# A change to a kernel

A Trainium2 kernel in Tile. Each change is traced through the code before it is run; then its result is given, and at the end why.

## The inputs

From the reference program:

~~~python
D_MODEL = 1024
BATCH = 1
SEQ = 1024
DEPTH = 1
DEC_BATCH = 8
DEC_SEQ = 8
PAST_LEN = 8192
PAGE_SIZE = 128
SGU_WIDTH = D_MODEL
SGU_GROUPS = 4
SGU_CHUNK = 128
MLSTM_WIDTH = D_MODEL
MLSTM_HEADS = 4
MLSTM_DK = MLSTM_WIDTH // MLSTM_HEADS
MLSTM_DV = MLSTM_WIDTH // MLSTM_HEADS
MLSTM_CHUNK = 128
POOL_WIDTH = D_MODEL
POOL_WINDOWS = (2, 4, 8, 16)
POOL_GROUPS = 4
POOL_BUF = 15
N_BRANCH = 3
EPS = 1e-6
IN_SIZES = (N_BRANCH * D_MODEL, SGU_WIDTH, SGU_WIDTH, SGU_WIDTH,
            MLSTM_WIDTH, MLSTM_WIDTH, MLSTM_WIDTH, MLSTM_WIDTH, MLSTM_WIDTH,
            MLSTM_HEADS, MLSTM_HEADS, POOL_WIDTH, POOL_WIDTH)
N_IN = sum(IN_SIZES)
kernel_name = "gated_sgu_mlstm_pool_decoder_step"
_first_inputs = setup_inputs
_narrow_inputs = setup_inputs
~~~

The reference program's inputs, by name, type and shape:

~~~text
x_prompt: float32 [1, 1024, 1024]
x_sample: float32 [8, 8, 1024]
c_prompt: float32 [1, 1024]
c_sample: float32 [8, 1024]
state_mlstm_C: float32 [1, 8, 4, 256, 256]
state_mlstm_n: float32 [1, 8, 4, 256]
state_mlstm_m: float32 [1, 8, 4]
state_pool: float32 [1, 8, 15, 1024]
w_mod: float32 [1, 1024, 3072]
b_mod: float32 [1, 3072]
norm_g: float32 [1, 1024]
w_in: float32 [1, 1024, 13320]
b_if: float32 [1, 8]
sgu_ln_g: float32 [1, 1024]
sgu_ln_b: float32 [1, 1024]
w_sgu: float32 [1, 4, 128, 128]
b_sgu: float32 [1, 4, 128]
mlstm_norm_g: float32 [1, 1024]
w_pool: float32 [1, 4, 256, 256]
pool_scale: float32 [1, 1024]
w_br_a: float32 [1, 1024, 1024]
w_br_b: float32 [1, 1024, 1024]
w_br_c: float32 [1, 1024, 1024]
w_out: float32 [1, 1024, 1024]
final_norm_g: float32 [1024]
~~~

## The kernel

This version passes the check below. Parts that the changes do not touch are left out, as marked.

~~~python
import numpy as np
import concourse.bacc as bacc
import concourse.bass as bass
import concourse.tile as tile
from concourse import mybir
from concourse.bass_utils import run_bass_kernel_spmd
F32 = mybir.dt.float32
F32R = mybir.dt.float32r
AF = mybir.ActivationFunctionType
ALU = mybir.AluOpType
PSUM = bass.MemoryType.PSUM
DRAM = bass.MemoryType.DRAM
D = 1024
TP = 1024
NB = 8
TS = 64
T = TP + TS
NH = 4
KT = 8
EPS = 1e-6
NEG = -1e30
GROUPS = ((0, 364), (364, 362), (726, 362))
WINDOWS = (2, 4, 8, 16)
PB = 15
SW = 1088
QK = 2
# ... lines 27 to 33 stand in the diff
    UNITS = 8
    def __init__(self, kb):
        self.kb = kb
        self.queue = []
        self.loads = []
        self.steps = []
        self.nload = 0
        self.nprep = 0
        self.live = 0
        self.units = 0
        self.ahead = 3
        self.defer = False
        self.pending = None
    def add(self, src, cols=256, seven=False):
        p = dict(src=src, cols=cols, seven=seven, u=[], raw={}, x=None)
        self.queue.append(p)
        n = len(self.loads)
        for q in range(4):
            self.loads.append((p, q))
        for j in range(7 if seven else 4):
            self.steps.append((p, j, n + ((1, 3, 3, 3, 4, 4, 4)[j] if seven else j + 1)))
        return p
    def raw(self, name):
        self.live += 1
        return self.kb.wraw.tile([128, 528], F32, tag="raw", name=self.kb.nm(name))
    def load(self):
        if self.nload >= len(self.loads):
            return
        p, q = self.loads[self.nload]
        t = p["raw"][q] = self.raw("raw")
# ... lines 64 to 66 left out
        else:
            c = p["cols"]
# ... lines 69 to 82 left out
    def step(self):
# ... lines 84 to 90 left out
        n = 512 if p["seven"] else 2 * p["cols"]
        V = kb.V
# ... lines 93 to 110 left out
        hi, lo = (kb.wsp.tile([128, 528], F32R, tag="u", name=kb.nm(x))[:, :n] for x in ("whi", "wlo"))
        kb.A.copy(hi, src)
# ... lines 113 to 126 left out
    def part(self, p, which, k, cols):
        c = p["cols"]
        o = (k % 2) * c
        return p["u"][k // 2][which][:, o + cols.start : o + cols.stop]
    def used(self, p):
        self.units -= len(p["u"])
class Builder:
    def __init__(self, tc, ins, outs):
# ... lines 135 to 138 left out
        self.V = tc.nc.vector
        self.A = tc.nc.scalar
        self.G = tc.nc.gpsimd
        self.PE = tc.nc.tensor
        self.S = tc.nc.sync
        self.side = []
        self.side2 = []
        self.banks = 0
        self.pace = 1
        self.owed = 0.0
        self.uid = 0
    def nm(self, s):
        self.uid += 1
        return f"{s}_{self.uid}"
    def slot(self, shape, dt=F32, name="s"):
        n = int(np.prod(shape[1:]))
        assert n <= SW, shape
        t = self.slots.tile([128, SW], dt, tag="s", name=self.nm(name))
# ... lines 157 to 162 left out
    def ps(self):
        return self.psum.tile([128, 512], F32, tag="ps", name=self.nm("ps"))
    def const(self, shape, name, dt=F32):
        return self.consts.tile(shape, dt, name=name)
    def cload(self, key, shape=None, src=None):
        src = self.i[key] if src is None else src
        t = self.const(list(shape or src.shape), "c_" + key)
        self.S.dma_start(t, src)
        return t
    def split(self, src, hi, lo):
        self.A.copy(hi, src)
        self.V.tensor_tensor(out=lo, in0=src, in1=hi.bitcast(F32), op=ALU.subtract)
# ... lines 175 to 179 left out
        self.G.tensor_tensor(out=y, in0=x, in1=self.mhalf[:p, :n], op=ALU.pow)
    def rsqrt_end(self, y, x, t):
        self.V.scalar_tensor_tensor(out=t, in0=y, scalar=-0.5, in1=x, op0=ALU.mult, op1=ALU.mult)
        self.V.tensor_tensor(out=t, in0=t, in1=y, op=ALU.mult)
        self.V.scalar_tensor_tensor(out=y, in0=t, scalar=1.5, in1=y, op0=ALU.add, op1=ALU.mult)
    def tick(self, n=1):
        self.advance(self.side2)
        self.owed += n
        while self.owed >= 1:
            self.owed -= 1
            self.advance(self.side)
# ... lines 191 to 198 left out
    def drain(self):
        while self.side or self.side2:
            self.advance(self.side)
# ... lines 202 to 210 left out
    def b_panel(self, panel, acts, evac, nk=KT, kouter=False, hook=None):
# ... lines 212 to 234 left out
        for u, (f, g) in enumerate(units):
            p = self.ps()
            for k in range(nk):
                mms(p, f, g, k)
                if k == nk // 2 - 1:
                    self.tick(self.pace / 2)
            evac(f, g, p[:, : GROUPS[g][1]])
            self.prep_some(panel, u, len(units))
            self.tick(self.pace / 2)
        self.st.used(panel)
    def a_panel(self, panel, acts, stack, evac, cols=256, order=range(9)):
        self.st.need(panel)
        part = self.st.part
        cs = slice(0, cols)
        for u, t in enumerate(order):
            p = self.ps()
            if t < 8:
                ts = slice(t * 128, t * 128 + 128)
                for k in range(KT):
                    ah, al = acts[k]
                    for j, (a, w) in enumerate(((ah, 0), (ah, 1), (al, 0))):
                        self.PE.matmul(p[:, :cols], a[:, ts], part(panel, w, k, cs),
                                       start=(k == 0 and j == 0), stop=(k == KT - 1 and j == 2))
                    if k == 3:
                        self.tick(self.pace / 2)
                evac(t, p[:, :cols])
            else:
                for k in range(KT):
                    for j in range(2):
                        self.PE.matmul(p[:, :cols], stack[:, k, :], part(panel, j, k, cs),
                                       start=(k == 0 and j == 0), stop=(k == KT - 1 and j == 1))
                r = self.tmp.tile([64, PW], F32, tag="smp", name=self.nm("smp"), bufs=2)
                self.A.copy(r[:, :cols], p[64:128, :cols])
                self.V.tensor_tensor(out=r[:, :cols], in0=r[:, :cols], in1=p[0:64, :cols], op=ALU.add)
                evac(t, r[:, :cols])
            self.prep_some(panel, u, 9)
            self.tick(self.pace / 2)
        self.st.used(panel)
    ORDER = (1, 5, 6, 7, 2, 3, 4)
    def seven(self, panel, B, evac, scale=None):
        V, A, PE, st = self.V, self.A, self.PE, self.st
        bank = {}
        for x, ns in (("p", (1, 2)), ("y", (5, 3)), ("x", (6,)), ("z", (7, 4))):
            t = self.pairs.tile([128, 2, 512], F32, tag=x, name=self.nm(x))
            for n in ns:
                bank[n] = t
        cut = lambda n: bank[n][:, :, :HT]
        def temp(name):
            return self.tmp.tile([128, 2 * HT], F32, tag="tt", name=self.nm(name), bufs=5).rearrange("p (g n) -> p g n", g=2)
# ... lines 284 to 288 left out
        for i, n in enumerate(self.ORDER):
# ... lines 290 to 300 left out
            if n == 1:
                u = temp("u")
                if scale is None:
                    A.copy(u, cut(1))
# ... lines 305 to 318 left out
                evac(0, 1, x)
            elif n == 4:
                add(u, u, 4)
                evac(1, 0, u)
            for _ in range(2):
                if st.units < st.UNITS and self.ahead(panel, i) < 6:
                    st.step()
            self.tick(self.pace)
    def ahead(self, panel, i):
        q = self.st.queue.index(panel)
        return len(panel["u"]) - i - 1 + (len(self.st.queue[q + 1]["u"]) if q + 1 < len(self.st.queue) else 0)
    def build(self):
        tc = self.tc
        with (
            tc.tile_pool(name="consts", bufs=1) as self.consts,
            tc.tile_pool(name="wraw", bufs=Stream.RAW) as self.wraw,
            tc.tile_pool(name="wsp", bufs=2 * Stream.UNITS) as self.wsp,
            tc.tile_pool(name="tmp", bufs=3) as self.tmp,
            tc.tile_pool(name="slots", bufs=34) as self.slots,
            tc.tile_pool(name="dram", bufs=1, space=DRAM) as self.dram,
        ):
            with tc.manual_schedule():
                self.body()
    def dtile(self, shape, name):
        return self.dram.tile(shape, F32, name=name)
    def body(self):
        i = self.i
        self.st = st = Stream(self)
        pan = {}
        for n in range(4):
# ... lines 349 to 355 stand in the diff
                pan[nm_, n] = st.add(src, 264 if g else 256)
        for n in range(MG7, 12):
            pan["mg", n] = st.add(i["w_in"][self.PANEL["mg"] + n])
        for x in (2, 0, 1):
            for n in range(4):
                pan["br", x, n] = st.add(i["w_br"][x * 4 + n])
        for n in range(4):
            pan["out", n] = st.add(i["w_out"][n])
        self.pan = pan
        self.qd = self.dtile([8, 128, T], "qd")
        self.kd = self.dtile([8, 128, T], "kd")
        self.vd = self.dtile([T, D], "vd")
        self.od = self.dtile([T, D], "od")
        self.zd = [self.dtile([128, T], f"zd{f}") for f in range(8)]
        self.uzd = self.dtile([8, 128, T], "uzd")
        self.vad = self.dtile([T, D], "vad")
        self.zcd = [self.dtile([128, T], f"zcd{f}") for f in range(8)]
        self.b12d = self.dtile([4, 2, 128, 2 * HT], "b12d")
        self.yd = {0: self.dtile([8, 128, T], "yd0"), 2: [self.dtile([128, T], f"yd2_{f}") for f in range(8)]}
        self.ybd = self.dtile([8, 128, T], "ybd")
        self.mgd = [self.dtile([128, T], f"mgd{f}") for f in range(24)]
        self.rowd = self.dtile([2, NH, T], "rowd")
        self.decd = self.dtile([NH, 16], "decd")
        self.gated = self.dtile([9, D], "gated")
        tc = self.tc
        with tc.tile_pool(name="psumA", bufs=8, space=PSUM) as self.psum:
            self.start()
        with tc.tile_pool(name="pairs", bufs=1, space=PSUM) as self.pairs:
            self.seven_panels()
        with tc.tile_pool(name="psumB", bufs=8, space=PSUM) as self.psum:
# ... lines 386 to 388 left out
    def start(self):
        i, V, A, G, PE, S = self.i, self.V, self.A, self.G, self.PE, self.S
        smp = slice(TP, T)
# ... lines 392 to 415 left out
        zero = self.zero = self.const([128, 64], "zero")
# ... lines 417 to 422 left out
        self.mhalf = self.const([128, 16], "mhalf")
        G.memset(self.mhalf, -0.5)
        ones = self.const([128, 1], "ones")
# ... lines 426 to 428 left out
        sc = self.const([128, KT, 9], "sc")
        A.activation(sc, cT, AF.Tanh, scale=0.5)
        V.scalar_tensor_tensor(out=sc, in0=sc, scalar=1.0, in1=cT, op0=ALU.add, op1=ALU.mult)
        V.tensor_scalar(sc, sc, 0.5, None, ALU.mult)
        A.copy(self.scs[:, :, 0:9], sc)
        V.tensor_tensor(out=self.scs[:, :, 32:41], in0=sc, in1=self.scs[:, :, 0:9].bitcast(F32), op=ALU.subtract)
        am = self.const([128, KT, 9], "am")
        sm = self.const([128, KT, 9], "sm")
        acc = []
        rs = self.const([128, 9], "rs")
        w0, w1 = self.pan["q", 0], self.pan["q", 1]
# ... lines 440 to 460 left out
        def mod_copy():
            n = nxt("mc")
            t = self.tmp.tile([64, PW], F32, tag="smp", name=self.nm("smp"), bufs=2)
            A.copy(t[:, :256], pmod[n][:64, :256])
# ... lines 465 to 489 left out
        def x_scale(on_act):
# ... lines 491 to 493 left out
            if on_act:
                A.activation(x[:, :TP], x[:, :TP], AF.Copy, scale=am[:, k, 0:1])
            else:
                V.tensor_scalar(x[:, :TP], x[:, :TP], am[:, k, 0:1], None, ALU.mult)
        def x_high():
            k = nxt("xh")
            hi = self.slot([128, T], F32R, name="xhi")
            A.copy(hi, xs[k])
# ... lines 502 to 523 left out
        def rms_sum():
# ... lines 525 to 528 left out
            ms = self.const([128, 9], "ms")
            rt = self.const([128, 9], "rt")
# ... lines 531 to 535 left out
        def rms_rows():
            rb.append(self.slot([128, T], name="rb"))
            for b in range(3):
# ... lines 539 to 545 left out
                A.copy(rb[0][:, b * 512 : b * 512 + n], p[:, :n])
        def h_scale(eng):
            x = xs[nxt("hs")]
            eng.tensor_tensor(out=x, in0=x, in1=rb[0], op=ALU.mult)
        def h_make():
# ... lines 551 to 555 left out
            A.activation(hh[:, :TP], x[:, :TP], AF.Identity, bias=sm[:, k, 0:1])
            A.copy(hh[:, smp], x[:, smp])
            V.scalar_tensor_tensor(out=hl[:, :TP], in0=x[:, :TP], scalar=sm[:, k, 0:1], in1=hh[:, :TP].bitcast(F32),
# ... lines 559 to 564 left out
        def shift_split():
            self.scs2 = self.slot([128, KT, 64], F32R, name="scs2")
            V.tensor_copy(self.scs2, zero.unsqueeze(1).to_broadcast([128, KT, 64]))
            A.copy(self.scs2[:, :, 0:9], sm)
            V.tensor_tensor(out=self.scs2[:, :, 32:41], in0=sm, in1=self.scs2[:, :, 0:9].bitcast(F32), op=ALU.subtract)
        def shift_mm():
# ... lines 571 to 576 left out
            t = self.tmp.tile([64, PW], F32, tag="smp", name=self.nm("smp"), bufs=2)
            A.copy(t[:, :256], p[:64, :256])
            turned.append(t)
        def shift_turn():
# ... lines 581 to 584 left out
            r = self.tmp.tile([128, 2, 9], F32, tag="sw", name=self.nm("sw"), bufs=2)
            V.tensor_copy(r, p[:, 0:32].rearrange("p (f x) -> p f x", x=16)[:, :, 0:9])
            sw.append(r)
        def raw_rows():
            r = [self.slot([128, T], name="row") for _ in range(2)]
            for u in range(6):
# ... lines 591 to 593 left out
                else:
                    A.copy(r[f][:, g0 : g0 + n], sums[-1][u][:, :n])
            rows.append(r)
        def finish_rows(n):
# ... lines 598 to 600 left out
            for f in range(2):
                r = rows[n][f]
                A.activation(r[:, :TP], r[:, :TP], AF.Identity, bias=sw[n][:, f, 0:1])
# ... lines 604 to 626 left out
        self.side = [finish_rows(0), finish_rows(1), self.gen_factors(0), self.gen_factors(1)]
# ... lines 628 to 630 left out
        self.pace = 2
        self.b_panel(self.pan["q", 2], self.h, self.evac_rows(2, self.qd))
        self.drain()
        def hook(k):
# ... lines 635 to 637 left out
            if k in (1, 3):
                self.side = [self.gen_factors(2 + k // 2)]
# ... lines 640 to 642 left out
        self.b_panel(self.pan["q", 3], self.h, self.evac_rows(3, self.qd), kouter=True, hook=hook)
        self.drain()
        self.pace = 1
    def gen_factors(self, j):
        V, A = self.V, self.A
# ... lines 648 to 657 left out
        V.tensor_tensor(out=a0, in0=a1, in1=a0, op=ALU.subtract)
        V.tensor_tensor(out=a1, in0=b1, in1=a1, op=ALU.subtract)
        V.tensor_tensor(out=b1, in0=b1, in1=a0, op=ALU.subtract)
        V.tensor_tensor(out=b0, in0=b0, in1=b1, op=ALU.subtract)
# ... lines 662 to 682 left out
    def seven_panels(self):
        V, A, G, S = self.V, self.A, self.G, self.S
        W = 2 * HT
        view = lambda t: t.rearrange("p (g n) -> p g n", g=2)
        for nm_, n in self.SEVEN:
            if nm_ != "za":
# ... lines 689 to 697 left out
            def evac(f, t, src, nm_=nm_):
                d = row(f, t)
                if nm_ == "k":
                    if (f, t) == (0, 0):
                        A.mul(d, src, 0.0625)
                    else:
                        A.copy(d, src)
                    done(self.kd, f)
                elif nm_ == "u":
                    A.activation(d, src, AF.Gelu_apprx_tanh)
                elif nm_ == "mg":
                    A.activation(d, src, AF.Tanh, scale=0.5)
                    done(self.mgd, f)
                else:
                    x = self.tmp.tile([128, W], F32, tag="tt", name=self.nm("ev"), bufs=5)
                    x = view(x) if nm_ == "za" else d
                    A.activation(x, src, AF.Tanh, scale=0.5)
                    V.scalar_tensor_tensor(out=x, in0=x, scalar=1.0, in1=src, op0=ALU.add, op1=ALU.mult)
                    if nm_ == "za":
                        V.tensor_tensor(out=d, in0=d, in1=x, op=ALU.mult)
                    done({"zb": self.zd, "zc": self.zcd, "za": self.uzd}[nm_], f)
            self.seven(self.pan[nm_, n], self.B, evac, 0.0625 if nm_ == "k" else None)
# ... lines 720 to 722 left out
        self.hs = self.slot([128, KT, 128], F32R, name="hstack")
        for k in (4, 5, 6, 7, 0, 1, 2, 3):
            hh, hl = self.h[k]
            A.copy(self.hs[:, k, 0:64], hh[:, TP:T].bitcast(F32))
            G.tensor_copy(self.hs[:, k, 64:128], hl[:, TP:T].bitcast(F32))
        self.B = None
    def evac_rows(self, n, dst, scale=None):
        st = {}
        def evac(f, g, ps):
# ... lines 732 to 734 left out
            if scale is None:
                self.A.copy(st[f][:, g0 : g0 + w], ps)
# ... lines 737 to 741 left out
    def gen_gate(self):
        i, V, S, PE = self.i, self.V, self.S, self.PE
        row = self.slot([9, D], name="gate")
        bm = self.slot([9, D], name="bgate")
        S.dma_start(bm, i["bmodg"].partition_broadcast(9))
        def load(n):
            if n == 4:
                return None
            w = []
            for j in range(2):
                raw = self.slot([128, 4, 256], name="wg")
                S.dma_start(raw, i["w_mod"][8 + n][:, j * 4 : j * 4 + 4, :])
                w.append([raw, None, None])
            return w
        nxt = load(0)
        yield
        for n in range(4):
            w = nxt
            for j in range(2):
                w[j][1:] = [self.slot([128, 4, 256], F32R, name="wgs") for _ in range(2)]
                self.split(*w[j])
                yield
            nxt = load(n + 1)
            yield
            p = self.ps()
            for k in range(KT):
                for j in (1, 2):
                    PE.matmul(p[:64, :256], self.scs[:, k, :], w[k // 4][j][:, k % 4, :],
                              start=(k == 0 and j == 1), stop=(k == KT - 1 and j == 2))
            r = row[:, n * 256 : n * 256 + 256]
            self.A.copy(r, p[32:41, :256])
            V.tensor_tensor(out=r, in0=r, in1=p[0:9, :256], op=ALU.add)
            V.tensor_tensor(out=r, in0=r, in1=bm[:, n * 256 : n * 256 + 256], op=ALU.add)
            yield
        V.tensor_scalar(row, row, 0.5, None, ALU.mult)
        self.G.dma_start(self.gated, row)
        self.scs = None
        yield
    def inputs_of_mixers(self):
        i, V, A, G, S = self.i, self.V, self.A, self.G, self.S
        self.w_sguT = self.slot([128, NH, 128], name="sgc")
        self.bsgu = self.slot([128, 8, 128], name="bsgu")
        S.dma_start(self.w_sguT, i["w_sguT"])
        self.w_sguS = self.cload("w_sguS")
        cm = self.slot([128, 128], name="keep")
        S.dma_start(cm, i["keep"])
        cms = self.slot([64, 64], name="keepS")
        S.dma_start(cms, i["keepS"])
        for j in range(2):
            S.dma_start(self.bsgu.rearrange("p (g j) t -> p g j t", j=2)[:, :, j, :], i["b_sgu"].partition_broadcast(128))
        self.maskp = self.cload("maskp")
        self.masks = self.cload("masks")
        self.bmask = self.cload("bmask")
        self.bif = self.cload("b_ifT")
        self.sm0 = self.cload("state_mT")
        self.n0 = self.cload("state_nT")
        self.ngc = self.cload("mnorm_gT")
        self.psc = self.cload("pool_scaleT")
        self.invc = self.const([128, NH, 16], "invc")
        S.dma_start(self.invc, i["invcnt"].partition_broadcast(128))
        for g in range(NH):
            V.tensor_tensor(out=self.w_sguT[:, g, :], in0=self.w_sguT[:, g, :], in1=cm, op=ALU.mult)
            V.tensor_tensor(out=self.w_sguS[:, g, :], in0=self.w_sguS[:, g, :], in1=cms, op=ALU.mult)
        V.tensor_scalar(self.bsgu, self.bsgu, 0.5, None, ALU.mult)
# ... lines 806 to 819 stand in the diff
    def evac_tok(self, n, dst, kind):
        V, A = self.V, self.A
        st = {}
        def evac(t, src):
            m = src.shape[0]
            if t % 4 == 0:
                st[0] = self.slot([128, 4, 256], name="tok")
            out = st[0][:m, t % 4, :]
            v = src[:, :256]
            if kind == "copy":
                if m == 64:
                    V.tensor_copy(out, v)
                else:
                    A.copy(out, v)
            elif kind == "gelu":
                A.activation(out, v, AF.Gelu_apprx_tanh)
            else:
                A.activation(out, v, AF.Tanh, scale=0.5)
            if src.shape[1] > 256:
                A.copy(self.gsb[:m, t, :], src[:, 256:264])
            cs = slice(n * 256, n * 256 + 256)
            if t == 8:
                self.G.dma_start(dst[TP:T, cs], out)
            elif t % 4 == 3:
                r0 = (t - 3) * 128
                self.G.dma_start(dst[r0 : r0 + 512, cs].rearrange("(c p) f -> p c f", p=128), st[0])
        return evac
    def gen_sgu(self):
        i, V, A, G, PE, S = self.i, self.V, self.A, self.G, self.PE, self.S
        lg = self.slot([128, D], name="lng")
# ... lines 850 to 852 left out
        mv = self.const([128, 9, 2], "ln_mv")
        var = self.const([128, 9], "ln_var")
        rs = self.const([128, 9], "ln_rs")
        rt = self.const([128, 9], "ln_rt")
        def load(t):
            m = 128 if t < 8 else 64
            a = self.slot([128, D], name="va")
            S.dma_start(a[:m], self.vad[t * 128 : t * 128 + m])
            return a
        def stats(t, a):
            m = 128 if t < 8 else 64
            b6 = self.tmp.tile([128, 2, 6], F32, tag="b6", name=self.nm("b6"))
# ... lines 865 to 933 left out
    def gen_gates(self):
        i, V, A, G, PE, S = self.i, self.V, self.A, self.G, self.PE, self.S
        row = lambda nm_: self.slot([NH, T], name=nm_)
# ... lines 937 to 940 left out
        for which, dst in ((0, ir), (1, fr)):
            for b in range(3):
                p = self.ps()
                n = 0
                for t in range(b * 4, min(9, b * 4 + 4)):
                    m = 128 if t < 8 else 64
                    PE.transpose(p[:NH, n : n + m], self.gsb[:m, t, which * 4 : which * 4 + 4], self.ident[:m, :m])
# ... lines 948 to 951 left out
        V.scalar_tensor_tensor(out=ab, in0=fr, scalar=-1.0, in1=fr, op0=ALU.mult, op1=ALU.max)
# ... lines 953 to 955 left out
        V.scalar_tensor_tensor(out=fr, in0=fr, scalar=0.0, in1=ab, op0=ALU.min, op1=ALU.subtract)
# ... lines 957 to 960 left out
        V.tensor_tensor(out=ir, in0=ir, in1=b, op=ALU.subtract)
# ... lines 962 to 965 left out
        mc = self.const([NH, 17], "mc")
        mo = self.const([NH, 8], "mo")
        me = self.const([NH, 16], "me")
        dec = self.const([NH, 16], "dec")
        mns = self.const([NH, 8], "mns")
        V.memset(mc, 0.0)
        V.tensor_tensor_scan(mo, cm[:, 127:TP:128], b[:, 127:TP:128], 0.0, ALU.max, ALU.add)
# ... lines 973 to 976 left out
        parts = ((0, 8, 128, 0), (TP, 8, 8, 8))
# ... lines 978 to 987 left out
        V.tensor_copy(me[:, 0:8], m[:, 127:TP:128])
        V.tensor_copy(me[:, 8:16], m[:, TP + 7 : T : 8])
        V.tensor_tensor(out=dec, in0=mc[:, :16], in1=me, op=ALU.subtract)
        A.activation(dec, dec, AF.Exp)
        G.dma_start(self.decd, dec)
        V.tensor_tensor(out=mns, in0=me[:, 8:16], in1=b[:, TP + 7 : T : 8], op=ALU.add)
# ... lines 994 to 998 left out
        A.activation(wi, wi, AF.Exp)
        G.dma_start(self.rowd[1], wi)
        yield
        V.tensor_tensor(out=b, in0=b, in1=m, op=ALU.add)
        A.activation(b, b, AF.Exp, scale=-1.0)
        yield
        nmr = kp
        V.tensor_scalar(nmr, m, -1.0, None, ALU.mult)
        G.dma_start(self.rowd[0], nmr)
        V.tensor_scalar(b, b, 2.0, None, ALU.mult)
        yield
        we = m
        for p in parts:
            V.tensor_tensor(out=view(we, p), in0=view(ir, p), in1=col(me, p), op=ALU.subtract)
        A.activation(we, we, AF.Exp)
        yield
        self.cols = self.const([128, 3, 9, NH], "cols")
        pc = self.ps()
        for q, r in enumerate((ir, b, we)):
            for t in range(9):
                n = 128 if t < 8 else 64
                o = (q * 9 + t) * NH
                PE.transpose(pc[:n, o : o + NH], r[:, t * 128 : t * 128 + n], self.ident[:NH, :NH])
            if q < 2:
                yield
        pv = pc[:, :108].rearrange("p (q t h) -> p q t h", t=9, h=NH)
        for q in range(3):
            V.tensor_copy(self.cols[:, q, 0:8, :], pv[:, q, 0:8, :])
            V.tensor_copy(self.cols[:64, q, 8, :], pv[:64, q, 8, :])
        self.decb = self.const([128, NH, 16], "decb")
        S.dma_start(self.decb, self.decd.partition_broadcast(128))
# ... lines 1030 to 1036 stand in the diff
            w = WINDOWS[g]
            wp = self.slot([128, 2, 256], name="wp")
            S.dma_start(wp, i["w_pool"][g])
            wsl = self.slot([128, 2, 2, 256], F32R, name="wpsplit")
            self.split(wp, wsl[:, 0], wsl[:, 1])
            pbs, pss = {}, {}
            def evac_p(f, gr, ps, g=g, pbs=pbs, pss=pss):
                g0, n = GROUPS[gr]
                if gr == 0:
                    pbs[f] = self.slot([128, 16 + TP], name="pb")
                    if f == 0:
                        pss["t"] = self.slot([128, 976], name="psb")
                    small = lambda o, n: pss["t"][:, o : o + 8 * n].rearrange("p (b j) -> p b j", j=n)
                    pss[f] = small(f * 184, 23)
                    pss["n", f] = small(368 + f * 184, 23)
                    sp = small(736 + f * 120, PB)
                    S.dma_start(sp, i["state_poolT"][2 * g + f])
                    G.memset(pbs[f][:, 0:16], 0.0)
                    G.tensor_copy(pss[f][:, :, 0:PB], sp)
                np_ = min(n, TP - g0)
                A.copy(pbs[f][:, 16 + g0 : 16 + g0 + np_], ps[:, :np_])
                if np_ < n:
                    A.copy(pss[f][:, :, PB:23], ps[:, np_:n].rearrange("p (b j) -> p b j", j=8))
            self.b_panel(self.pan["p", g], self.h, evac_p)
            def gen_pool(g=g, w=w, pbs=pbs, pss=pss, wsl=wsl):
                pooled = {}
                gates = {}
                for f in range(2):
                    pb, sb = pbs[f], pss[f]
                    cur, cs = pb, sb
                    bufs = [self.slot([128, 16 + TP], name="pa") for _ in range(2 if w > 2 else 1)]
# ... lines 1068 to 1071 left out
                    while sh < w:
                        nx, ns = bufs[lvl % 2], sbufs[lvl % 2]
                        lo_ += sh
                        V.tensor_tensor(out=nx[:, lo_:], in0=cur[:, lo_:], in1=cur[:, lo_ - sh : 16 + TP - sh], op=ALU.add)
                        V.tensor_tensor(out=ns[:, :, lo_:], in0=cs[:, :, lo_:], in1=cs[:, :, lo_ - sh : 23 - sh], op=ALU.add)
                        cur, cs = nx, ns
# ... lines 1078 to 1082 left out
                    V.scalar_tensor_tensor(out=po[:, 16:TP], in0=cur[:, 32:], scalar=1.0 / w, in1=pb[:, 32:],
# ... lines 1084 to 1086 left out
                    V.scalar_tensor_tensor(out=po[:, TP:].rearrange("p (b j) -> p b j", j=8), in0=cs[:, :, PB:],
                                           scalar=1.0 / w, in1=sb[:, :, PB:], op0=ALU.mult, op1=ALU.subtract)
                    G.tensor_copy(npp[:, 2 * g + f, :], pb[:, 1 + TP :])
                    G.tensor_copy(nps[:, 2 * g + f, :, :], sb[:, :, 8:23])
                    yield
                    hi = self.slot([128, T], F32R, name="phi")
                    lo = self.slot([128, T], F32R, name="plo")
                    self.split(po, hi, lo)
                    pooled[f] = (hi, lo)
                    yield
                for f in range(2):
                    gates[f] = self.slot([128, T], name="zc")
                    S.dma_start(gates[f], self.zcd[2 * g + f])
                yield
                for f in range(2):
                    for gr in range(3):
                        g0, n = GROUPS[gr]
                        p = self.ps()
                        fs = slice(f * 128, f * 128 + 128)
                        for k in range(2):
                            ah, al = pooled[k]
                            for j, (ww, a) in enumerate(((0, ah), (0, al), (1, ah))):
                                self.PE.matmul(p[:, :n], wsl[:, ww, k, fs], a[:, g0 : g0 + n],
                                               start=(k == 0 and j == 0), stop=(k == 1 and j == 2))
                        z = gates[f][:, g0 : g0 + n]
                        V.scalar_tensor_tensor(out=z, in0=z, scalar=self.psc[:, 2 * g + f : 2 * g + f + 1], in1=p[:, :n],
                                               op0=ALU.mult, op1=ALU.mult)
                        if gr == 2:
                            G.dma_start(self.yd[2][2 * g + f], gates.pop(f))
                        yield
                if g == 3:
# ... lines 1118 to 1127 stand in the diff
                g0, w = GROUPS[g]
                if g == 0:
                    st[f] = self.slot([128, T], name="mg")
                A.activation(st[f][:, g0 : g0 + w], ps, AF.Tanh, scale=0.5)
                if g == 2:
                    G.dma_start(self.mgd[2 * n + f], st.pop(f))
            if n < 11:
                self.b_panel(self.pan["mg", n], self.h, evac)
            else:
                self.acts = {}
                for _ in self.prep_y(2):
                    pass
                while self.side and self.banks:
                    self.advance(self.side)
                self.b_panel(self.pan["mg", n], self.h, evac, kouter=True, hook=self.prep_rest(2))
                self.h = None
    def prep_y(self, x):
        self.acts[x] = []
        self.raws = []
        for n in range(4):
            yield
            if n < 3:
                self.prep_load(x)
            if n:
                self.prep_split(x)
    def prep_load(self, x):
        k = len(self.acts[x]) + len(self.raws)
        if k >= KT:
            return
        lo = self.slot([128, T], F32R, name="ylo")
# ... lines 1158 to 1178 left out
    def lstm_tail(self, c, m, t1, st6, den, h0=0, nh=NH):
        V, G = self.V, self.G
        sm = self.tmp.tile([128, 8, NH], F32, tag="lsm", name=self.nm("lsm"), bufs=2)
        mv = self.tmp.tile([128, NH, 2], F32, tag="lmv", name=self.nm("lmv"), bufs=2)
        for h in range(nh):
            V.bn_aggr(mv[:m, h, :], st6[:m, h, :])
        r, v, rs, rt = (sm[:m, j, :nh] for j in range(4))
        V.tensor_tensor(out=r, in0=den[:m, :nh], in1=self.cols[:m, 1, c, h0 : h0 + nh], op=ALU.max)
        V.reciprocal(r, r)
        V.tensor_tensor(out=v, in0=r, in1=r, op=ALU.mult)
        V.tensor_tensor(out=v, in0=v, in1=mv[:m, :nh, 1], op=ALU.mult)
# ... lines 1190 to 1193 left out
        V.tensor_tensor(out=rs, in0=rs, in1=r, op=ALU.mult)
        for h in range(nh):
            V.tensor_scalar(t1[:m, h, :], t1[:m, h, :], mv[:m, h, 0:1], rs[:, h : h + 1], ALU.subtract, ALU.mult)
        yield
    def lstm_out(self, m, t1, t0):
        V, G, PE = self.V, self.G, self.PE
        tf = t1.rearrange("p h e -> p (h e)")
# ... lines 1201 to 1209 left out
        G.dma_start(self.ybd[:, :, t0 : t0 + m].rearrange("f p t -> p f t"), yb[:, :, :m])
    def weights_rows(self, c, m, t0, mask):
        rb = self.slot([128, 2, NH, m], name="rb")
        for j in range(2):
            self.S.dma_start(rb[:, j], self.rowd[j, :, t0 : t0 + m].partition_broadcast(128))
        return rb
    def gen_prompt(self):
        V, A, G, PE, S = self.V, self.A, self.G, self.PE, self.S
        C = [self.slot([128, 2, 2, 258], name="C") for _ in range(2)]
        def loads(s):
            c, hp = divmod(s, 2)
            x = dict(s=s, c=c, hp=hp, t0=c * 128)
# ... lines 1222 to 1234 left out
            S.dma_start(v[:, :, 0:256], self.vd[ts, 512 * hp : 512 * hp + 512].rearrange("t (h e) -> t h e", e=256))
# ... lines 1236 to 1239 left out
        def decays(x):
# ... lines 1241 to 1243 left out
            for h in range(2):
                A.activation(r[:, h, :], r[:, h, :], AF.Exp, bias=self.cols[:, 0, x["c"], 2 * x["hp"] + h : 2 * x["hp"] + h + 1])
# ... lines 1246 to 1264 left out
        def weigh(x):
# ... lines 1266 to 1268 left out
            w = [self.cols[:, 2, x["c"], 2 * x["hp"] + h : 2 * x["hp"] + h + 1] for h in range(2)]
# ... lines 1270 to 1272 left out
            A.copy(P[:, 0], E)
# ... lines 1274 to 1287 left out
        def gated(x):
            x["den"] = self.tmp.tile([128, NH], F32, tag="den", name=self.nm("den"), bufs=2)
            x["st6"] = self.tmp.tile([128, NH, 6], F32, tag="st6", name=self.nm("st6"), bufs=2)
            for h, p in enumerate(x["pn"]):
                A.activation(x["den"][:, h : h + 1], p[:, 256:257], AF.Abs, scale=2.0)
                o = x["o"][:, h, :]
                V.scalar_tensor_tensor(out=o, in0=o, scalar=1.0, in1=p[:, :256], op0=ALU.add, op1=ALU.mult)
                V.bn_stats(x["st6"][:, h, :], o)
# ... lines 1296 to 1318 left out
        def out(x):
# ... lines 1320 to 1322 left out
            G.dma_start(self.ybd[fs, :, x["t0"] : x["t0"] + 128].rearrange("f p t -> p f t"), x["yb"])
# ... lines 1324 to 1329 left out
        for s in range(17):
# ... lines 1331 to 1355 left out
            if x:
                update(x)
                gated(x)
                x["tail"] = self.lstm_tail(x["c"], 128, x["o"], x["st6"], x["den"], 2 * x["hp"], 2)
# ... lines 1360 to 1363 left out
        npo = self.const([128, NH, 2], "npo")
# ... lines 1365 to 1370 left out
    def gen_sample(self):
        i, V, A, G, PE, S = self.i, self.V, self.A, self.G, self.PE, self.S
        m, c, t0 = TS, 8, TP
        qk = self.slot([128, 2, 8, m], name="qk")
        S.dma_start(qk[:, 0], self.qd[:, :, t0:T].rearrange("f p t -> p f t"))
        S.dma_start(qk[:, 1], self.kd[:, :, t0:T].rearrange("f p t -> p f t"))
        rb = self.weights_rows(c, m, t0, self.masks)
        v = self.slot([64, NH, 258], name="v")
        S.dma_start(v[:, :, 0:256], self.vd[t0:T].rearrange("t (h e) -> t h e", e=256))
# ... lines 1380 to 1382 left out
        V.tensor_tensor(out=rb[:m, 0], in0=rb[:m, 0], in1=self.masks.unsqueeze(1).to_broadcast([m, NH, m]), op=ALU.add)
        E = self.slot([64, 2, NH, m], name="E")
        for h in range(NH):
            A.activation(E[:, 0, h, :], rb[:m, 0, h, :], AF.Exp, bias=self.cols[:m, 0, c, h : h + 1])
        vst = [self.slot([96, NH, 258], F32R, name="vst") for _ in range(2)]
        vh = self.slot([64, NH, 258], F32R, name="vh")
        A.copy(vh, v)
# ... lines 1390 to 1394 left out
        V.tensor_tensor(out=E[:, 1], in0=p[:m, : NH * m].rearrange("p (h t) -> p h t", t=m), in1=E[:, 0], op=ALU.mult)
        for j in range(2):
            r = slice(j * 32, j * 32 + 32)
            vf = vh[r].bitcast(F32)
            A.copy(vst[j][0:32], vf)
            G.tensor_copy(vst[j][32:64], vf)
            V.tensor_tensor(out=vst[j][64:96], in0=v[r], in1=vf, op=ALU.subtract)
        yield
        kw = self.slot([64, NH, 256], name="kw")
        kh = self.slot([64, NH, 256], F32R, name="kh")
        kst = [self.slot([96, NH, 256], F32R, name="kst") for _ in range(2)]
        for j in range(2):
            p = self.ps()
            for f in range(4):
                PE.transpose(p[:m, f * 128 : f * 128 + 128], qk[:, 1, j * 4 + f, :], self.ident)
            for h in range(2):
                A.activation(kw[:, 2 * j + h, :], p[:m, h * 256 : h * 256 + 256], AF.Copy,
                             scale=self.cols[:m, 2, c, 2 * j + h : 2 * j + h + 1])
        A.copy(kh, kw)
        yield
        for j in range(2):
            r = slice(j * 32, j * 32 + 32)
            kf = kh[r].bitcast(F32)
            A.copy(kst[j][0:32], kf)
            A.copy(kst[j][64:96], kf)
            V.tensor_tensor(out=kst[j][32:64], in0=kw[r], in1=kf, op=ALU.subtract)
        yield
        t1 = self.slot([64, NH, 258], name="t1")
        for h in range(NH):
            p = self.ps()
            PE.matmul(p[:m, :258], E[:, 1, h, :], v[:, h, :], start=True, stop=True)
            A.copy(t1[:, h, :], p[:m, :258])
        qv = qk[:, 0].rearrange("p (h d) t -> p h d t", d=2)
        for d in range(2):
            V.tensor_tensor(out=qv[:, :, d, :], in0=qv[:, :, d, :], in1=rb[:, 1], op=ALU.mult)
        qh = self.slot([128, 2, 8, m], F32R, name="qh")
        self.split(qk[:, 0], qh[:, 0], qh[:, 1])
        st6 = self.tmp.tile([128, NH, 6], F32, tag="st6", name=self.nm("st6"), bufs=2)
        den = self.tmp.tile([128, NH], F32, tag="den", name=self.nm("den"), bufs=2)
        no = self.const([128, NH, 8, 2], "no")
        qz = [self.slot([128, SW], F32R, name="qz") for _ in range(2)]
        for d in range(2):
            G.tensor_copy(qz[d].rearrange("p (a b) -> p a b", b=64), self.zero.unsqueeze(1).to_broadcast([128, 17, 64]))
        yield
        pair, spl, kms, pns = {}, {}, {}, {}
        def load(n):
            if n >= 16:
                return
            h, b2 = divmod(n, 4)
            Ct = pair[n] = self.slot([128, 2, 2, 258], name="C0")
            for b in range(2):
                S.dma_start(Ct[:, b, :, 0:256], i["state_C"][2 * b2 + b, h].rearrange("(d p) e -> p d e", p=128))
            G.tensor_copy(Ct[:, :, :, 256], self.n0[:, h, 2 * b2 : 2 * b2 + 2, :])
            G.memset(Ct[:, :, :, 257:258], 0.0)
        def head(h):
            if h >= NH:
                return
            for d in range(2):
                z = qz[d].rearrange("p (b x) -> p b x", x=136)
                for j in range(2):
                    V.tensor_copy(z[:, :, j * 64 : j * 64 + 8],
                                  qh[:, j, 2 * h + d, :].bitcast(F32).rearrange("p (b t) -> p b t", t=8))
            km = kms[h] = [self.slot([96, 4, 256], F32R, name="km") for _ in range(2)]
            for b in range(8):
                V.tensor_scalar(km[b // 4][:, b % 4, :], kst[b // 4][:, h, :].bitcast(F32), self.bmask[:, b % 4 : b % 4 + 1], None, ALU.mult)
        def parts(x):
            if x >= 32:
                return
            Cs = spl[x] = self.slot([128, 2, 2, 258], F32R, name="Cs")
            self.split(pair[x // 2][:, x % 2], Cs[:, 0], Cs[:, 1])
        def finish_head(h):
            pn = pns.pop(h)
            r = t1[:, h, :]
            V.tensor_tensor(out=r, in0=r, in1=pn[0:64, :258], op=ALU.add)
            u = self.tmp.tile([64, PW], F32, tag="smp", name=self.nm("smp"), bufs=2)
            A.copy(u[:, :258], pn[64:128, :258])
            V.tensor_tensor(out=r, in0=r, in1=u[:, :258], op=ALU.add)
            A.activation(den[:m, h : h + 1], t1[:, h, 256:257], AF.Abs, scale=2.0)
# ... lines 1473 to 1475 left out
        yield
        parts(0)
        yield
        parts(1)
        yield
        for x in range(32):
            h, bb = divmod(x, 8)
            Ct, Cs = pair[x // 2][:, bb % 2], spl.pop(x)
            if bb == 0:
                pns[h] = self.ps()
            for d in range(2):
                for j in range(2):
                    PE.matmul(pns[h][:, :258], qz[d][:, bb * 128 : bb * 128 + 128], Cs[:, j, d, :],
                              start=(bb == 0 and d == 0 and j == 0), stop=(bb == 7 and d == 1 and j == 1))
            pu = []
            for d in range(2):
                p = self.ps()
                PE.matmul(p[:, :258], kms[h][bb // 4][:, bb % 4, d * 128 : d * 128 + 128], vst[bb // 4][:, h, :],
                          start=True, stop=True)
                pu.append(p)
            parts(x + 2)
            for d in range(2):
                V.scalar_tensor_tensor(out=Ct[:, d, :], in0=Ct[:, d, :], scalar=self.decb[:, h, 8 + bb : 9 + bb],
                                       in1=pu[d][:, :258], op0=ALU.mult, op1=ALU.add)
            G.dma_start(self.o["C_s"][bb, h].rearrange("(d p) e -> p d e", p=128), Ct[:, :, 0:256])
            if bb % 2:
                G.tensor_copy(no[:, h, bb - 1 : bb + 1, :], pair.pop(x // 2)[:, :, :, 256])
                load(x // 2 + 2)
            if bb == 7:
                kms.pop(h)
                head(h + 1)
                finish_head(h)
            yield
        o = self.slot([64, NH, 256], name="o")
        S.dma_start(o, self.od[t0:T].rearrange("t (h e) -> t h e", e=256))
        yield
        t2 = self.slot([64, NH, 256], name="t2")
        for h in range(NH):
            V.scalar_tensor_tensor(out=t2[:, h, :], in0=o[:, h, :], scalar=1.0, in1=t1[:, h, 0:256], op0=ALU.add, op1=ALU.mult)
            V.bn_stats(st6[:m, h, :], t2[:, h, :])
        t1 = t2
        G.dma_start(self.o["n_s"], no)
        yield from self.lstm_tail(c, m, t1, st6, den)
        yield
        self.lstm_out(m, t1, t0)
        yield
    def finish(self):
        i, V, A, G, S = self.i, self.V, self.A, self.G, self.S
        merged = {}
        mh = {}
        mstack = None
        out = {}
        self.merd = [self.dtile([128, T], f"merd{f}") for f in range(8)]
        for xi, x in enumerate((2, 0, 1)):
            for n in range(4):
                mg = {}
                def load(f, x=x, xi=xi, n=n, mg=mg):
                    mg[f] = self.slot([128, T], name="mgr")
                    S.dma_start(mg[f], self.mgd[x * 8 + 2 * n + f])
                    if xi == 2:
                        merged[2 * n + f] = self.slot([128, T], F32R, name="merged")
                        S.dma_start(merged[2 * n + f].bitcast(F32), self.merd[2 * n + f])
                def evac(f, g, ps, x=x, xi=xi, n=n, mg=mg, load=load):
                    g0, w = GROUPS[g]
                    ft = 2 * n + f
                    if f not in mg:
# ... lines 1542 to 1564 left out
                if n < 3 or xi == 2:
                    self.b_panel(self.pan["br", x, n], acts, evac)
                else:
# ... lines 1568 to 1570 left out
                    while self.side and self.banks:
                        self.advance(self.side)
                    self.b_panel(self.pan["br", x, n], acts, evac, kouter=True, hook=self.prep_rest(y))
# ... lines 1574 to 1578 left out
        for k in range(KT):
            A.copy(mstack[:, k, 0:64], acts[k][0][:, TP:].bitcast(F32))
            A.copy(mstack[:, k, 64:128], acts[k][1][:, TP:].bitcast(F32))
# ... lines 1582 to 1594 left out
        ssq = self.const([128, 9, 4], "ssq")
        fin = self.const([128, 9, 4], "fin")
# ... lines 1597 to 1615 left out
        for n in range(4):
            cs = slice(n * 256, n * 256 + 256)
            def evac(t, src, n=n, cs=cs):
# ... lines 1619 to 1624 left out
                tt = self.tmp.tile([128, 2 * HT], F32, tag="tt", name=self.nm("tt"), bufs=5)
                V.tensor_tensor(out=tt[:m, :256], in0=gt[:m, cs], in1=src, op=ALU.mult)
                V.tensor_tensor(out=x, in0=x, in1=tt[:m, :256], op=ALU.add)
                t2 = self.tmp.tile([128, 2 * HT], F32, tag="tt", name=self.nm("tt"), bufs=5)
# ... lines 1629 to 1634 left out
            self.a_panel(self.pan["out", n], acts, mstack, evac, order=order if n == 3 else range(9))
        final(order[-1], 1)
_BLOCKS = (("mg", 0, 12), ("u", 3072, 4), ("va", 4096, 4), ("za", 5120, 4), ("q", 6144, 4), ("k", 7168, 4),
           ("v", 8192, 4), ("ob", 9216, 4), ("zb", 10240, 4), ("p", 11272, 4), ("zc", 12296, 4))
# ... lines 1639 to 1644 left out
Builder.SEVEN = tuple((b, n) for b in ("k", "zb", "zc") for n in range(4)) + tuple(
    (b, n) for n in range(4) for b in ("u", "za")) + tuple(("mg", n) for n in range(MG7))
# ... lines 1647 to 1654 left out
def _layout(x):
# ... lines 1656 to 1658 left out
    tok = np.concatenate([a["x_prompt"][0], a["x_sample"].reshape(TS, D)], 0)
# ... lines 1660 to 1680 left out
    w7 = np.concatenate([wi[:, c0[b] : c0[b] + 1024] for b in ("k", "zb", "zc", "u", "za")]
                        + [wi[:, : 256 * MG7]], 1)
    L["w_in7"] = w7.reshape(2, 4, 128, 20 + MG7, 2, 128).transpose(3, 0, 4, 2, 1, 5).reshape(20 + MG7, 2, 2, 128, 512)
# ... lines 1684 to 1716 left out
    first[0:TP:128] = True
    first[TP::8] = True
# ... lines 1719 to 1722 left out
_OUTS = {"y": (T, D), "C_p": (NH, 256, 256), "n_p": (128, NH, 2), "m_p": (NH, 1), "pool_p": (128, 8, PB),
         "C_s": (NB, NH, 256, 256), "n_s": (128, NH, 8, 2), "m_s": (NH, 8), "pool_s": (128, 8, 8, PB),
         "sgu": (TS, D)}
def kernel(**inputs):
# ... lines 1727 to 1738 left out
    return (
        g["y"][:TP].reshape(1, TP, D),
        g["y"][TP:].reshape(NB, 8, D),
# ... lines 1742 to 1751 left out
~~~

## The check

Each version is built for the chip and then run in the instruction-level simulator with its race detector on. The run must end, and the outputs must be finite and agree with the reference within bounds. A version can fail by a data race, a semaphore race, a deadlock, NaN or inf, wrong values, a read of memory that it has not written, or a refusal by the build. The simulator fills memory that was never written with NaN and refuses most reads of bytes that still belong to an earlier tile. Tile gives a tile its slot at its first write; tiles of one tag take their slots in the order in which the code first writes them, while other ready work may be reordered; a deadlock over slots is found when the kernel is built.

## Change 1, to the kernel above

~~~diff
--- before.py
+++ after.py
@@ -27,7 +27,7 @@
 NQ = KT // QK
 PW = 264
 HT = 272
-MG7 = 5
+MG7 = 8
 PACE = 1.5
 class Stream:
     RAW = 7
@@ -349,7 +349,7 @@
             pan["q", n] = st.add(i["w_in"][self.PANEL["q"] + n])
         for nm_, n in self.SEVEN:
             pan[nm_, n] = st.add(i["w_in7"][self.PANEL7[nm_] + n], seven=True)
-        for nm_, ns in [(x, (n,)) for n in range(4) for x in ("p", "va")] + [(x, range(4)) for x in ("v", "ob")]:
+        for nm_, ns in [(x, (n,)) for n in range(4) for x in ("p", "v")] + [(x, range(4)) for x in ("va", "ob")]:
             for n in ns:
                 g = nm_ == "v" and n == 0
                 src = i["w_v0"] if g else i["w_in"][self.PANEL[nm_] + n]
@@ -806,14 +806,11 @@
         V.tensor_scalar(self.ngc, self.ngc, 0.5, None, ALU.mult)
         V.tensor_scalar(self.psc, self.psc, 0.5, None, ALU.mult)
         self.drain()
+        self.gsb = self.const([128, 9, 8], "gsb")
         self.pool_branch()
-        self.pace = PACE
-        self.gsb = self.const([128, 9, 8], "gsb")
+        self.side += [self.gen_gates(), self.gen_gate(), self.gen_sample(), self.gen_sgu(), self.gen_prompt()]
         for n in range(4):
-            self.a_panel(self.pan["v", n], self.h, self.hs, self.evac_tok(n, self.vd, "copy"),
-                         cols=264 if n == 0 else 256)
-            if n == 0:
-                self.side += [self.gen_gates(), self.gen_sgu(), self.gen_gate(), self.gen_sample(), self.gen_prompt()]
+            self.a_panel(self.pan["va", n], self.h, self.hs, self.evac_tok(n, self.vad, "gelu"))
         for n in range(4):
             self.a_panel(self.pan["ob", n], self.h, self.hs, self.evac_tok(n, self.od, "tanh"))
         self.hs = None
@@ -1030,7 +1027,7 @@
         yield
     def pool_branch(self):
         i, V, A, G, S = self.i, self.V, self.A, self.G, self.S
-        self.pace = 1.2
+        self.pace = PACE
         npp = self.const([128, 8, PB], "npp")
         nps = self.slot([128, 8, 8, PB], name="nps")
         for g in range(4):
@@ -1118,10 +1115,9 @@
                     G.dma_start(self.o["pool_p"], npp)
                     G.dma_start(self.o["pool_s"], nps)
             self.side.append(gen_pool())
-            self.a_panel(self.pan["va", g], self.h, self.hs, self.evac_tok(g, self.vad, "gelu"))
+            self.a_panel(self.pan["v", g], self.h, self.hs, self.evac_tok(g, self.vd, "copy"), cols=256 if g else 264)
     def merge_gates(self):
         V, A, G, S = self.V, self.A, self.G, self.S
-        self.pace = 1.4
         for n in range(MG7, 12):
             st = {}
             def evac(f, g, ps, n=n):
~~~

### Trace

1. Hunks in order.
   - `MG7 = 8` lengthens `Builder.SEVEN`, `w_in7`, and the panels that write `mgd`.
   - The queue order becomes p0, v0, ..., p3, v3, va0..3, ob0..3.
   - `gsb` is made before `pool_branch`. The side list gets gates, gate, sample, sgu, prompt after `pool_branch`, and the va panels run before ob.
   - The pace in `pool_branch` is PACE = 1.5 instead of 1.2.
   - The last panel of each pool round is now v, into `vd`. `merge_gates` loses `self.pace = 1.4`.

2. Do layout and loop agree on `MG7`? `reshape(2, 4, 128, 20 + MG7, 2, 128)` needs (20+8)*256 columns. The concatenation gives 5*1024 + 256*8 = 7168 = 28*256. `Builder.SEVEN` yields mg 0..7, while `for n in range(MG7, 12)` covers 8..11 both in the queue and in `merge_gates`. Each `mgd[f]`, f = 0..23, therefore still has one writer. The mg evac takes its `done(self.mgd, f)` path for n = 5, 6, 7 as for 0..4. The `PANEL7` definition is left out. This closes as far as printed.

3. Does consumption follow the stream? `pool_branch` takes p g, then v g. Then come `self.pan["va", n]` for 0..3 and ob for 0..3. The queue has the same order, and `ahead` is called only in `seven`.

4. Width of v0: `g = nm_ == "v" and n == 0` gives 264 columns. `cols=256 if g else 264` gives 264 for g = 0 and 256 later. In `evac_tok`, `src.shape[1] > 256` holds only for v0, where `gsb[:m, t, :]` is written for all nine t. `gsb` exists by then, and `gen_gates` is appended after v3, so every read follows its writer. In the sample tile, `r` has PW = 264 columns, enough for `r[:, :cols]`.

5. `vad` readers: `gen_sgu` loads `self.vad[t*128 : ...]` and is now appended before the va panels. Could it start too early? It stands fourth. Each a_panel gives 8*(0.75+0.75) + 0.75 = 12.75 ticks, so four va panels give 51. The printed yields ahead of it are `gen_gate` 1 + 4*4 + 1 = 18, `gen_sample` over 39, and `gen_gates` at least 7, already 64. If `advance` steps the head generator (its lines are left out), sgu starts after the va panels have finished. The distance is at least 13 ticks, which closes this read.

6. `vd`, `qd` and `kd` readers in `gen_sample`: all v panels are complete before the side list is extended, and q and k were complete earlier. These close by program order.

7. `od` reader in `gen_sample`: after the 32 trips stands `S.dma_start(o, self.od[t0:T]...)`. It covers all 1024 columns of rows 1024..1087. The writers are the t == 8 stores of the four ob panels, `self.G.dma_start(dst[TP:T, cs], out)`. The last of them, columns 768:1024, is issued near tick 51 + 51 - 0.75, about 101. Tile orders a read after writes traced earlier. A write traced later cannot feed an earlier read.

8. When is that load traced?
   - Sample's printed yields before it: after `vst` 1, `kh` 1, `kst` 1, `qz` 1, then 3 around `parts(0)` and `parts(1)`, then 32, making 39.
   - `gen_gate` adds 18 and `gen_gates` prints 7: after `rowd[1]`, after the Exp of `b`, after `nmr`, after `we`, two for q < 2, one at the end. The sum is 64.
   - Hidden lines in `gen_gates` may add about six from its transpose loop and about six more. Hidden lines in sample may add a few.
   - `gen_pool` of g = 3 has 4 + 1 + 6 printed yields, perhaps 8 more in its window loop, against 12.75 ticks in v3. The leftover is 0 to about 8.
   - The estimate is tick 64 to about 90.

9. Trip by hand with tick 87: 87 - 51 = 36, and 36/12.75 = 2.8. The ob panels 0 and 1 are stored, panel 2 is near its end, and panel 3 has not begun. Columns 768:1024 of `od[TP:T]` have no writer before the load. With the smallest count, tick 64 falls at the start of ob panel 1. Only more than about 37 hidden yields would move the load past tick 101.

10. Did the removed placement cover this? Formerly the side list began after v0, with 3 + 4 panels or 89 ticks, and `gen_sgu` stood before sample. The load came at 64 plus hidden yields plus all of sgu's, which pushes it past the ob panels. The change removes sgu from in front of it and adds only 13 ticks of panels. No printed line in sample waits for ob to end.

11. Slots, 34 of tag "s", while sample runs during ob. The base is h 16, `hs` 1, `sgc` 1, `bsgu` 1, tok 1, that is 20. Sample holds `kst` 2, `vst` 2, `t1` 1, `qh` 1, `qz` 2, C0 2, Cs 2, km 2, that is 14. The total is 34, an exact fit: `parts(x + 2)` comes after the last matmul on Cs x, and `pair.pop` comes before the next load. `scs` ends with `gen_gate`, and `nps` ends with its store. No overflow follows from these lines, though there is no margin.

12. PSUM: pool, a_panel and sample all draw from tag "ps", 8 banks. Sample holds `pns[h]` across trips, plus two `pu`, plus the panel's one bank. No pressure appears.

13. Pace after ob: `merge_gates` now inherits 1.5, since both `pool_branch` and the former code leave PACE there. It only alters interleaving. `gen_prompt` reads `od` too, but it comes after sgu, well past tick 102.

14. Weighing: the one place that does not close is the load of `od[t0:T]` traced before ob panel 3 stores its last columns. Those bytes were never written, so the load would be the first thing met; the NaN would follow it. The count depends on hidden yields and on the left-out `advance`, which keeps some doubt. The exact slot fit is the second risk. The forecast is a read of unwritten memory.

Verdict before the run: it reads memory that it has not written, or goes out of bounds (chance of passing: 40 in 100).

### Result

The version produced NaN or inf.

~~~text
NonfiniteError: od_77 has 32768 nan elements, 50%
~~~

## Trying a fix

Steps 7 to 9 found it: `gen_sample` loads `od[t0:T]`, 64 × 1024 = 65536 elements, too early. The 32768 NaN elements, 50%, equal two 256-column ob panels, 2 and 3. `gen_sample` needs `gen_sgu` ahead again, after va, and a guard on ob's end.

~~~diff
--- before.py
+++ after.py
@@ -809,7 +809,8 @@
         self.gsb = self.const([128, 9, 8], "gsb")
         self.pool_branch()
-        self.side += [self.gen_gates(), self.gen_gate(), self.gen_sample(), self.gen_sgu(), self.gen_prompt()]
+        self.side += [self.gen_gates(), self.gen_gate()]
         for n in range(4):
             self.a_panel(self.pan["va", n], self.h, self.hs, self.evac_tok(n, self.vad, "gelu"))
+        self.side += [self.gen_sgu(), self.gen_sample(), self.gen_prompt()]
         for n in range(4):
             self.a_panel(self.pan["ob", n], self.h, self.hs, self.evac_tok(n, self.od, "tanh"))
@@ -1502,4 +1503,6 @@
                 head(h + 1)
                 finish_head(h)
+            yield
+        while self.hs is not None:
             yield
         o = self.slot([64, NH, 256], name="o")
~~~

`self.hs = None` follows the last ob panel, so the guarded load is traced after all four stores; `gen_sgu` joins after every `vad` store. The guard rarely waits, since `gen_sgu` and 39 yields precede it. The risks are a side list that runs dry during va and leaves `gen_prompt` later against the reads of `ybd`, and a slot total shifted by `gen_sgu` running first. Both rest on left-out lines; passing is more likely than not. Chance of passing: 66 in 100.

The patched version passed the check.

The pass confirms that the load of `od[t0:T]` now follows every ob store; the patched version was not run on a chip. The loop on `self.hs` cures the fault by itself if the left-out `advance` tolerates it. Queueing `gen_sgu` and `gen_sample` after va adds order and gives up running `gen_sample` beside va. No hunk was tested alone, and how often the guard waits is not shown.

## Why change 1 failed

Here Tile by itself makes the read wait only for writes traced before it. In the passing kernel `self.gen_sgu()` stood ahead of `self.gen_sample()` and delayed the load past ob, by a count of yields and with no check. A chip would be harmed: the load would fetch whatever those DRAM bytes held, and the sample rows would be gated with it.

The trace in hindsight. The trace reached the real cause; the checker reported it as non-finite elements, not as the read of unwritten memory that was forecast. Steps 7 to 9 decided it.

Step 9 is short in its case of tick 87: "Columns 768:1024" have no writer. At tick 87 ob panel 2 has not stored either (88.5), so 512:1024 are unwritten, exactly the reported half.

Step 10 misleads in "adds only 13 ticks of panels": those ticks do not delay the load. They move the last ob store from about 89 to about 102 ticks after the side list is extended, so the load has to come later still.

Step 13 misleads in "the former code leave PACE there": PACE stood after ob, but the removed line in `merge_gates` then set `self.pace = 1.4`, so the pace of that part did change. Its "well past tick 102" for the prompt rests on the left-out sgu yields.

Steps 5 and 8 rested on the left-out `advance`, and step 8 also on guessed hidden yields; the 50% supports a load between 75.75 and 88.5. The message does not name the load: one of `od` in `gen_prompt` for 128 rows and two heads would also have 128 × 512 = 65536 elements. `gen_sample` stands ahead of `gen_prompt` in the list, so its load is met first if `advance` steps the head generator. The slot doubt of step 11 is settled for the build: a deadlock over slots is found when the kernel is built, and the failing version was built, since its message comes from the run. The patched version passed too, with `gen_sgu` ahead of `gen_sample`.

To carry over. When generators that are advanced by ticks are reordered against the panels that feed them, count the yields ahead of each DRAM load against the ticks until its last writer is traced, for every tensor it reads. In straight code Tile by itself orders a load only behind writes already traced. A wait on a flag that is set after the last writer holds whatever the count.
